# A change to a kernel

A Trainium2 kernel in raw Bass. Each change is traced through the code before it is run; then its result is given, and at the end why.

## The inputs

From the reference program:

~~~python
D_MODEL = 1024
BATCH = 1
SEQ = 1024
DEPTH = 1
PLE_DIM = 256
MLA_HEADS = 4
QK_NOPE_DIM = 128
QK_ROPE_DIM = 64
QK_HEAD_DIM = QK_NOPE_DIM + QK_ROPE_DIM
V_HEAD_DIM = 128
Q_LORA_RANK = 256
KV_LORA_RANK = 128
ROPE_THETA = 10000.0
MLA_WIDTH = MLA_HEADS * V_HEAD_DIM
Q_BLOCK = 128
MLSTM_HEADS = 4
MLSTM_HEAD_DIM = 128
MLSTM_WIDTH = MLSTM_HEADS * MLSTM_HEAD_DIM
CONV_WIDTH = 4
CHUNK = 64
D_MIX = MLA_WIDTH + MLSTM_WIDTH
IN_SIZES = (Q_LORA_RANK, KV_LORA_RANK, QK_ROPE_DIM, MLSTM_WIDTH, MLSTM_WIDTH, MLSTM_WIDTH, MLSTM_WIDTH, MLSTM_HEADS, MLSTM_HEADS)
D_IN = sum(IN_SIZES)
D_FF = ((8 * D_MODEL + 3 * 256 - 1) // (3 * 256)) * 256
EPS = 1e-6
N_MIXERS = 2
POOL_EXPAND = 2
D_POOL = POOL_EXPAND * D_MODEL
POOL_WINDOWS = (2, 4, 8, 16)
N_POOL_GROUPS = len(POOL_WINDOWS)
POOL_GROUP = D_POOL // N_POOL_GROUPS
HEAD_DIM = 64
N_HEADS = D_MODEL // HEAD_DIM
N_KV = 4
HPG = N_HEADS // N_KV
D_ATT = N_HEADS * HEAD_DIM
D_KV = N_KV * HEAD_DIM
N_BRANCH = 3
def setup_inputs(seed=0):
    out = dict(first_inputs(seed))
    for name, value in second_inputs(seed + 1).items():
        if name != "x":
            out[name + "_2"] = value
    return out
def setup_inputs(seed=0):
    import zlib
    import numpy as np
    out = dict(_drawn_inputs(seed))
    spreads = {}
    factors = {'q_norm': 5.979,
     'kv_norm': 3.629,
     'conv_b': 18.407,
     'gate_bias_i': 200.0,
     'ln_g_2': 21.896,
     'ln_b_2': 22.506,
     'pool_scale_2': 73.297,
     'mlstm_norm': 7.061}
    for name, (base, spread) in spreads.items():
        noise = np.random.default_rng([zlib.crc32(name.encode()), seed]).standard_normal(out[name].shape)
        drawn = base * np.exp(spread * noise) if base else spread * noise
        out[name] = __import__('jax').numpy.asarray(drawn.astype(out[name].dtype))
    for name, factor in factors.items():
        out[name] = (out[name] * factor).astype(out[name].dtype)
    return out
~~~

## The kernel

This version passes the check below. Parts that the changes do not touch are left out, as marked.

~~~python
from contextlib import ExitStack
import concourse.bass as bass
from concourse import mybir
F32 = mybir.dt.float32
F32R = mybir.dt.float32r
I32 = mybir.dt.int32
ACT = mybir.ActivationFunctionType
ALU = mybir.AluOpType
AX = mybir.AxisListType
P = 128
S = 1024
D = 1024
HALF = 512
TB = S // P
# ... lines 15 to 34 left out
ALPHA = 2.0 ** 0.25
# ... lines 36 to 39 left out
KB = 1024
# ... lines 41 to 48 left out
        self.sem, self.at = sem, 0
    def mark(self, instruction):
        instruction.then_inc(self.sem, 1)
        self.at = self.at + 1
# ... lines 53 to 57 left out
def build(nc, a, out):
    ctx = ExitStack()
    with ctx:
        def sem(name):
            return ctx.enter_context(nc.semaphore(name))
        Z = 200 * KB + 8000
        ARENA = Z + 15 * KB
        base = 1152
        ctx.enter_context(nc.sbuf_tensor("arena", [P, ARENA // 4], F32))
        def at(name, shape, offset, dt=F32):
            return nc.alloc_sbuf_tensor_at(name, shape, dt, offset=base + offset)
        A, B, C, E, M = 56 * KB, 120 * KB, 152 * KB, 184 * KB, 200 * KB
        SLOT = [0, 16 * KB, 32 * KB, C, C + 16 * KB]
        S2 = SLOT[2]
        w_hi = [at(f"w_hi{s}", [P, 2048], SLOT[s], F32R) for s in range(5)]
        w_lo = [at(f"w_lo{s}", [P, 2048], SLOT[s] + 8 * KB, F32R) for s in range(5)]
# ... lines 74 to 79 left out
        SPARE = M + 2560
        causal = at("causal", [P, P], SPARE)
        cols = at("cols", [P, 304], SPARE + 4224)
# ... lines 83 to 107 left out
        u_hi = at("u_hi", [P, KD, S], A, F32R)
        u_lo = at("u_lo", [P, KD, S], A + 32 * KB, F32R)
# ... lines 110 to 112 left out
        rot = at("rot", [P, S], SPARE)
        c_q = at("c_q", [P, 2, S], S2)
        c_kv = at("c_kv", [P, S], S2 + 8 * KB)
        c_q_hi = at("c_q_hi", [P, 2, S], SLOT[0], F32R)
        c_q_lo = at("c_q_lo", [P, 2, S], S2, F32R)
        c_kv_hi = at("c_kv_hi", [P, S], SLOT[0] + 8 * KB, F32R)
        c_kv_lo = at("c_kv_lo", [P, S], S2 + 8 * KB, F32R)
        k_pe = at("k_pe", [P, S], S2 + 12 * KB)
# ... lines 121 to 138 left out
        wq_hi = at("wq_hi", [P, 2, WQ], SLOT[0] + 12 * KB, F32R)
        wkv_hi = at("wkv_hi", [P, NOPE + VH], SLOT[0] + 12 * KB + 8 * WQ, F32R)
        q_n_hi = at("q_n_hi", [P, S], A, F32R)
        q_n_lo = at("q_n_lo", [P, S], SLOT[1], F32R)
        q_pe = at("q_pe", [P, S], A + 4 * KB)
        q_pe_lo = at("q_pe_lo", [P, S], A + 4 * KB, F32R)
        q_pe_hi = at("q_pe_hi", [P, S], SLOT[1] + 4 * KB, F32R)
        k_n_hi = at("k_n_hi", [P, S], A + 8 * KB, F32R)
        k_n_lo = at("k_n_lo", [P, S], SLOT[1] + 8 * KB, F32R)
        k_pe_hi = at("k_pe_hi", [P, S], A + 36 * KB, F32R)
        k_pe_lo = at("k_pe_lo", [P, S], SLOT[1] + 12 * KB, F32R)
        v_n = at("v_n", [P, TB, P], A + 12 * KB)
        probs = at("probs", [P, 2, S], A + 16 * KB)
        probs_t = at("probs_t", [P, TB, P], A + 24 * KB)
        mq_h = at("mq_h", [P, S], A + 28 * KB)
        mk_h = at("mk_h", [P, S], A + 32 * KB)
        r_b = at("r_b", [P, S], A + 40 * KB)
        h_nat = at("h_nat", [P, TB, P + 1], A + 44 * KB)
        sink = at("sink", [P, P], A + 44 * KB + 4 * TB * (P + 1))
        O1 = A + 49 * KB
# ... lines 159 to 167 left out
        x_blk = at("x_blk", [P, D], SLOT[1])
        h1_blk = at("h1_blk", [P, D], SLOT[1] + 4 * KB)
        f_blk = at("f_blk", [P, D], SLOT[1] + 8 * KB)
        ffn_gain = at("ffn_gain", [P, D], SLOT[1] + 12 * KB)
        post_gain = at("post_gain", [P, D], SPARE)
        f_part = [[(at(f"f_hi{k}{n}", [P, 4, HALF], A + 32 * KB * n + 16 * KB * k, F32R),
                    at(f"f_lo{k}{n}", [P, 4, HALF], A + 32 * KB * n + 16 * KB * k + 8 * KB, F32R))
# ... lines 175 to 177 left out
                 for i, o in enumerate(f_sum_at)]
        f_raw = [at(f"fs_raw{i}", [P, 4, HALF], o + 8 * KB) for i, o in enumerate(f_sum_at)]
        f_raw.append(at("fs_raw3", [P, 4, HALF], C))
        f_sum.append(f_part[0][1])
        f_tmp = at("f_tmp", [P, 4, HALF], C + 16 * KB)
        y = at("y", [P, TB, D], B)
        f_copy = at("f_copy", [P, 4, HALF], C)
        silu_g = at("silu_g", [P, 4, HALF], C + 8 * KB)
        hid = at("hid", [P, 4, HALF], C + 16 * KB)
        raw_w = [stage, at("raw_w1", [P, 2, 1024], SLOT[1])]
        w_sum = [at("w_sum0", [P, 4, HALF], SLOT[1] + 8 * KB), at("w_sum1", [P, 4, HALF], C + 24 * KB)]
        ring_at = [4 * KB * i for i in range(4)] + [S2 + 4 * KB * i for i in range(4)]
        ring = [(at(f"ring_hi{i}", [P, HALF], o, F32R), at(f"ring_lo{i}", [P, HALF], o + 2 * KB, F32R))
                for i, o in enumerate(ring_at)]
        hid_in = [at("hid_in0", [P, 4, HALF], A), at("hid_in1", [P, 4, HALF], A + 24 * KB)]
        hid_hi = [at("hid_hi0", [P, 2, S], E, F32R), at("hid_hi1", [P, 2, S], A + 8 * KB, F32R)]
        hid_lo = [at("hid_lo0", [P, 2, S], E + 8 * KB, F32R), at("hid_lo1", [P, 2, S], A + 16 * KB, F32R)]
        p_nat = at("p_nat", [P, TB, PLE], C)
        p_hi = at("p_hi", [P, 2, S], S2, F32R)
        p_lo = at("p_lo", [P, 2, S], S2 + 8 * KB, F32R)
        junk2 = at("junk2", [P, D], C + 8 * KB)
        h1_in = at("h1_in", [P, TB, D], A + 32 * KB)
        ffn_post_gain = at("ffn_post_gain", [P, D], SPARE)
        pp = at("pp", [P, KD, S], C)
        h2_hi = at("h2_hi", [P, KD, S], A, F32R)
        h2_lo = at("h2_lo", [P, KD, S], A + 32 * KB, F32R)
        sig = at("sig", [P, 2, HALF], S2 + 12 * KB)
# ... lines 205 to 215 stand in the diff
        u_row = [at("u_row0", [P, W1], Z + 8320), at("u_row1", [P, W1], C + 8 * KB + 8 * W1)]
        z_buf = at("z_buf", [P, 4, HALF], C)
        win = at("win", [P, 2, W1], C + 8 * KB)
        y2 = at("y2", [P, TB, D], A + 32 * KB)
        m_in = at("m_in", [P, 4, S], B)
        z_in = at("z_in", [P, 2, 4, HALF], B + 16 * KB)
        m_lo = at("m_lo", [P, 4, S], A, F32R)
        m_hi = at("m_hi", [P, 4, S], A + 16 * KB, F32R)
        g_hi = at("g_hi", [P, 4, S], C, F32R)
        g_lo = at("g_lo", [P, 4, S], C + 16 * KB, F32R)
        gt = at("gt", [P, 2, HALF], Z)
        ln_gain = at("ln_gain", [P, D], E)
        ln_bias = at("ln_bias", [P, D], E + 4 * KB)
        ln_sink = at("ln_sink", [P, D], E + 8 * KB)
        ln_dev = at("ln_dev", [P, 2, D], Z + 4 * KB)
        ps = ctx.enter_context(nc.psum_tensor("ps", [P, 8, HALF], F32))
        psf = ps[:].rearrange("p b n -> p (b n)")
        gate_dram = nc.dram_tensor("gate_rows", [4, HEADS, S], F32, kind="Internal").ap()
        h1_dram = nc.dram_tensor("h1_rows", [S, D], F32, kind="Internal").ap()
        x3_dram = nc.dram_tensor("x3_rows", [S, D], F32, kind="Internal").ap()
        m_dram = nc.dram_tensor("m_rows", [8, P, 2 * S], F32, kind="Internal").ap()
        z_dram = nc.dram_tensor("z_rows", [8, P, 4 * HALF], F32, kind="Internal").ap()
        hid_dram = nc.dram_tensor("hid_rows", [FG, P, 4 * HALF], F32, kind="Internal").ap()
        row_sd = sem("row_sd")
        rows_full = sem("rows_full")
        rows_hi = sem("rows_hi")
        rows_split = sem("rows_split")
# ... lines 243 to 286 left out
        pg_full, sig_ready, x3_ready, x3_hi_ready, x3_split = map(sem, (
            "pg_full", "sig_ready", "x3_ready", "x3_hi_ready", "x3_split"))
        out_full, y2_added, out_tile_used = map(sem, ("out_full", "y2_added", "out_tile_used"))
        xr_full, xr_ready, xr_stored, xr_last = map(sem, ("xr_full", "xr_ready", "xr_stored", "xr_last"))
        xs_ready, xs_hi_ready, xs_split = map(sem, ("xs_ready", "xs_hi_ready", "xs_split"))
        c11_ready, pm_ready, zs_ready, z_stored = map(sem, ("c11_ready", "pm_ready", "zs_ready", "z_stored"))
        m_stored = [sem("m_stored0"), sem("m_stored1")]
        m_back = [sem("m_back0"), sem("m_back1")]
        z_back, y2_in = sem("z_back"), sem("y2_in")
        pm_hi_ready, pm_split = sem("pm_hi_ready"), sem("pm_split")
        grp_full, gt_ready, g_hi_ready, g_split = map(sem, ("grp_full", "gt_ready", "g_hi_ready", "g_split"))
        ln_mean, ln_shift, ln_normed, ln_gained, out_ready, pool_rows_ready, out_stored = map(sem, (
            "ln_mean", "ln_shift", "ln_normed", "ln_gained", "out_ready", "pool_rows_ready", "out_stored"))
        dve_own = Chain(sem("dve_own"))
        act_own = Chain(sem("act_own"))
        T_OUT, T_PLE, T_PG, T_POOL = 10, 14, 15, 19
        def k_rows(w):
            return w.rearrange("(k p) n -> p k n", p=P)
        w_in, w_out, w_gate, w_up, w_down = a["w_in"][0], a["w_out"][0], a["w_gate"][0], a["w_up"][0], a["w_down"][0]
        w_pp, w_pg = a["w_ple_proj"][0], a["w_ple_gate"][0]
        pw_in, pw_grp, pw_out = a["pool_w_in_2"][0], a["pool_w_grp_2"][0], a["pool_w_out_2"][0]
        def half_cols(w, h, c0):
            return k_rows(w)[:, 4 * h:4 * h + 4, bass.ds(c0, 256)]
        def half_rows(w, h, r0):
            return w[bass.ds(r0 + P * h, P), :]
        def wcols(s, k, m):
            c = k * 256 + m * P
            return w_hi[s][:, c:c + P], w_lo[s][:, c:c + P]
        N_QUADS = 2 * FG - 2
        POOL_QUADS = 16
# ... lines 317 to 323 stand in the diff
            return 8 + 7 * q + (4 * FG if isinstance(q, int) and q >= N_QUADS else 0)
        PHASE = (1, 3, 2, 0)
        def pool_col(q):
# ... lines 327 to 333 stand in the diff
            r = 0 if t < 2 else (t - 1) % 2
            return raw_w[r][:, k, :].rearrange("p (k n) -> p k n", k=4)[:, :, c * P:(c + 1) * P]
        def raw_landed(t):
            return 32 if t == 0 else 32 * (t // 2) if t % 2 == 0 else 32 * ((t - 1) // 2 + 2)
        def score_bank(i):
            return 6 * HALF if i < 4 else P if i == 4 else 0
        slot_of = (0, 2, 4, 3)
        def msplit_at(t, e):
            return (1 + t + 2 * e if t < 2 else 2 * t + e + 1)
        def sp_program(sp):
            def load(t, sources):
                for h in range(2):
                    sp.wait_ge(parted[h], t)
                    src, view = sources(h)
                    sp.dma_start(view, src).then_inc(staged[h], 16)
            def cols_tile(w, c0):
                return lambda h: (half_cols(w, h, c0), stage[:, h, :].rearrange("p (k n) -> p k n", k=4))
            def rows_tile(w, r0):
                return lambda h: (half_rows(w, h, r0), stage[:, h, :])
            def x_rows(t):
                sp.dma_start(x_nat[:, t, :], a["x"][0, t * P:(t + 1) * P, :]).then_inc(rows_in[t], 16)
            def column(dst, src):
                sp.dma_start(dst, src, **SMALL).then_inc(cols_in, 16)
            src, view = zip(*(cols_tile(w_in, 0)(h) for h in range(2)))
            for t in range(2):
                x_rows(t)
            for h in range(2):
# ... lines 361 to 475 left out
                rows = h1_dram[2 * b * P:2 * (b + 1) * P, :].rearrange("(t p) n -> p t n", p=P)
                sp.dma_start(h1_in[:, 2 * b:2 * b + 2, :], rows).then_inc(rows_in[b], 16)
            sp.wait_ge(quad_summed, 4 * N_QUADS)
            sp.dma_start(p_nat[:], a["p"][0, 0].rearrange("(t p) c -> p t c", p=P)).then_inc(p_in, 16)
            down_loads(3, 1)
            with sp.Fori(2, 5, 1) as i:
                for e in range(2):
                    down_loads(2 * i + e, e)
            down_loads(FG - 1, 0)
            sp.wait_ge(w_split, 7 * N_QUADS + 8 + 4 * FG - 4)
            load(T_PLE, rows_tile(w_pp, 0))
            def grp_load(g):
                grp = pw_grp.rearrange("g c d -> (g c) d")
                load(T_POOL + 3 * g, lambda h: (
                    grp[GW * PHASE[g] + 256 * h:GW * PHASE[g] + 256 * h + 256, :].rearrange("(k p) n -> p k n", p=P),
                    stage[:, h, :].rearrange("p (k n) -> p k n", k=2)))
            def m_load(g):
                for e in range(2):
                    sp.dma_start(m_in[:, 2 * e:2 * e + 2, :].rearrange("p c n -> p (c n)"), m_dram[2 * g + e]).then_inc(m_back[e], 16)
            def z_load(g):
                for e in range(2):
                    sp.dma_start(z_in[:, e, :, :].rearrange("p b n -> p (b n)"), z_dram[2 * g + e]).then_inc(z_back, 16)
            load(T_PG, cols_tile(w_pg, 0))
            for j in range(1, 4):
                load(T_PG + j, cols_tile(w_pg, 256 * j))
            for h in range(2):
                sp.wait_ge(parted[h], T_POOL)
# ... lines 503 to 514 stand in the diff
                    if q < POOL_QUADS:
                        sp.wait_ge(w_split, blocks_split(N_QUADS + q - 2) + 7)
                        load_raw(q % 2, raw_cols(q % 2, pw_in, pool_col(q)))
                if i == 7:
                    sp.wait_ge(w_split, blocks_split(LAST_Q) + 7)
                    grp_load(0)
                    for c in range(2):
                        sp.wait_ge(m_stored[c], 16 * 2)
                    sp.wait_ge(prod_full, quad_full(LAST_Q, 0))
                    m_load(0)
                for c in range(2):
                    sp.wait_ge(pm_ready, 2 * i + c + 1)
                    sp.dma_start(m_dram[i][:, c * S:(c + 1) * S], u_row[c][:, HALO:W1]).then_inc(m_stored[c], 16)
                if i == 7:
                    sp.wait_ge(z_stored, 16 * 2)
                    sp.wait_ge(prod_full, quad_full(LAST_Q, 4))
                    z_load(0)
                sp.wait_ge(zs_ready, 4 * i + 4)
                sp.dma_start(z_dram[i], z_buf[:].rearrange("p b n -> p (b n)")).then_inc(z_stored, 16)
            def out_load(g, r):
# ... lines 535 to 541 stand in the diff
            out_load(0, 1)
            for c in range(2):
                sp.wait_ge(m_stored[c], 16 * 8)
            sp.wait_ge(z_stored, 16 * 8)
            for g in range(1, GROUPS):
                grp_load(g)
                sp.wait_ge(pm_split, 4 * g)
                m_load(g)
                sp.wait_ge(gt_ready, 8 * g)
                z_load(g)
                out_load(g, 0)
                out_load(g, 1)
            sp.dma_start(ln_gain[:], a["ln_g_2"][0].partition_broadcast(P)).then_inc(gains_in, 16)
            sp.dma_start(ln_bias[:], a["ln_b_2"][0].partition_broadcast(P)).then_inc(gains_in, 16)
            for t in STORE_ORDER:
                earlier = sum(e < t for e in POOL_BIAS)
                if t in POOL_BIAS:
                    sp.wait_ge(pool_rows_ready, earlier + 1)
                else:
                    sp.wait_ge(out_ready, t - earlier + 1)
                sp.dma_start(out[0, t * P:(t + 1) * P, :], y2[:, t, :]).then_inc(out_stored, 16)
            sp.wait_ge(out_stored, 16 * TB)
        def half(n):
            return slice(n * HALF, (n + 1) * HALF)
        def pool_program(pool):
            g = nc.gpsimd
            own = Chain(consts)
# ... lines 569 to 734 left out
            pool.wait_ge(pg_full, 4)
            part(T_PG + 2, 0, landed(T_PG + 2))
            pool.wait_ge(pg_full, 8)
            part(T_PG + 3, 1, landed(T_PG + 3))
            pool.wait_ge(raw_in[0], pool_landed(0))
            pool.wait_ge(pg_full, 12)
            pool.wait_ge(w_summed, 4 * N_QUADS + 4)
            for o in FIRST_ORDER:
                src = wblock(3, o // 6, 0 if o == 0 else 1) if o in (0, 4, 6) else w_sum_first[:, SUM_OF[o], :]
                split_block(o, src)
            pool.wait_ge(xs_split, 3)
# ... lines 746 to 774 left out
        def pe_program(pe):
# ... lines 776 to 891 left out
            def scores(h, s):
# ... lines 893 to 897 left out
                for c0, c1 in ((0, min(edge, (i + 1) * P)), (edge, (i + 1) * P)):
# ... lines 899 to 903 left out
                    for j, (q, k) in enumerate(passes):
                        last = mm(psf[:, o + c0:o + c1], q[:, blk], k[:, cs], start=(j == 0), stop=(j == 5))
                        if j == 0 and c1 == (i + 1) * P:
                            mm(psf[:, o + i * P:o + c1], ident_r[:], causal_r[:], start=False, stop=False)
                last.then_inc(s_full, 1)
            def probs_transposed(h, s):
# ... lines 910 to 914 left out
                for j in range(Q_ORDER[s] + 1):
                    last = tr(psf[:, 1024 + j * P:1024 + (j + 1) * P],
# ... lines 917 to 1017 left out
            def whole_quad(bank0, slot0, order, first):
                for b in order:
# ... lines 1020 to 1026 left out
                    for k in range(KD):
# ... lines 1028 to 1030 left out
                        terms.append((w_h[:, cs], w_l[:, cs], f_h[:, k % 4, :], f_l[:, k % 4, :]))
# ... lines 1032 to 1116 left out
                          w_lo[1][:, k * 1024 + m * P:k * 1024 + (m + 1) * P],
                          p_hi[:, k, ts], p_lo[:, k, ts]) for k in range(2)]
                three(ps[:, j % 4, :], terms).then_inc(pp_full, 1)
                if j in H2_AFTER:
                    h2_transposed(H2_AFTER[j])
            def x3_rows(t):
                b = ROW_BANK[t]
                for k in range(KD):
                    last = tr(ps[:, b + k // 4, (k % 4) * P:(k % 4 + 1) * P], x_raw[:, k, t * P:(t + 1) * P], ident[:])
                last.then_inc(xr_full, 1)
            pe.wait_ge(rows_split, 32 + 2 * TB)
            for i in range(4):
                tile_ready(T_PG + i)
                for j in range(4):
                    b = 4 * (i % 2) + j
                    if i == 0:
                        pe.wait_ge(pp_taken, 12 + j + 1)
                    if i >= 2:
                        pe.wait_ge(sig_ready, 4 * (i - 2) + j + 1)
                    proj_t(b, i % 2, j % 2, j // 2, h2_hi, h2_lo).then_inc(pg_full, 1)
                    if i == 3 and j == 2:
                        pe.wait_ge(sig_ready, 12)
                        pe.wait_ge(x3_ready, 14)
                        x3_rows(0)
                        x3_rows(1)
            pe.wait_ge(sig_ready, 14)
            x3_rows(2)
# ... lines 1144 to 1150 stand in the diff
                    x3_rows(3)
# ... lines 1152 to 1169 stand in the diff
            pe.wait_ge(xr_ready, 8)
            quad(N_QUADS + 1, 4, x_factors)
            for i in range(1, 8):
                q = N_QUADS + 2 * i
                pe.wait_ge(c11_ready, i)
                pe.wait_ge(quad_summed, 4 * q - 4)
                quad(q, 0, x_factors)
                pe.wait_ge(zs_ready, 4 * i)
                pe.wait_ge(quad_summed, 4 * q)
                quad(q + 1, 4, x_factors)
            for g in range(GROUPS):
                n8, n16 = 8 * g, 16 * g
                tile_ready(T_POOL + 3 * g)
                s = (1 + 3 * g) % 2
                if g == 0:
                    pe.wait_ge(c11_ready, 8)
                    pe.wait_ge(quad_summed, 4 * LAST_Q)
                    for k in range(4):
                        pe.wait_ge(pm_split, k + 1)
                        for m in range(4):
                            c = k * 512 + m * P
                            x_h, x_l = m_hi[:, k, 0:HALF], m_lo[:, k, 0:HALF]
                            mm(ps[:, m, :], w_hi[s][:, c:c + P], x_h, start=(k == 0), stop=False)
                            mm(ps[:, m, :], w_hi[s][:, c:c + P], x_l, start=False, stop=False)
                            last = mm(ps[:, m, :], w_lo[s][:, c:c + P], x_h, start=False, stop=(k == 3))
                            if k == 3:
                                last.then_inc(grp_full, 1)
# ... lines 1197 to 1210 left out
                for hf in range(2):
                    for r in range(2):
# ... lines 1213 to 1216 left out
                        for j in range(8 * hf, 8 * hf + 8):
# ... lines 1218 to 1223 left out
                            for k in range(2):
                                ts, c = slice(t * P, (t + 1) * P), k * 1024 + n * HALF
                                terms.append((g_hi[:, 2 * r + k, ts], g_lo[:, 2 * r + k, ts],
# ... lines 1227 to 1232 left out
        def act_program(act):
# ... lines 1234 to 1236 left out
            def x_norm(t):
                act.wait_ge(rows_in[t], 16)
                act_own.do(act, f(junk0[:], x_nat[:, t, :], ACT.Square, accum_out=stat_a[:, t:t + 1]))
                f(stat_b[:, t:t + 1], stat_a[:, t:t + 1], ACT.Sqrt, bias=EPS, scale=1.0 / D).then_inc(row_sd, 1)
# ... lines 1241 to 1243 left out
            for q in range(TB // 2):
                x_norm(2 * q)
                x_norm(2 * q + 1)
                for t in (2 * q, 2 * q + 1):
                    for j in range(2):
                        act.wait_ge(rows_full, 2 * t + j + 1)
                        f(u_hi[:, 4 * j:4 * j + 4, t * P:(t + 1) * P],
                          ps[:, 4 + 2 * (t % 2) + j, :].rearrange("p (k n) -> p k n", k=4),
                          ACT.Copy).then_inc(rows_hi, 1)
            act.wait_ge(rot_ang, 1)
            f(rot[0:64, :], ang[0:64, :], ACT.Sin, scale=0.5).then_inc(rot_sin, 1)
# ... lines 1255 to 1257 left out
            for n in range(2):
                for m in range(2):
                    act.wait_ge(in_full, 2 * n + m + 1)
                    f(c_q[:, m, half(n)], ps[:, 2 * n + m, :], ACT.Copy).then_inc(in_taken, 1)
            for n in range(2):
                act.wait_ge(in_full, 5 + n)
                f(c_kv[:, half(n)], ps[:, 4 + n, :], ACT.Copy).then_inc(in_taken, 1)
            for n in range(2):
                act.wait_ge(in_full, 7 + n)
                b = 6 + n
                f(k_pe[0:64, half(n)], ps[0:64, b, :], ACT.Copy)
                f(k_pe[64:96, half(n)], ps[32:64, b, :], ACT.Copy)
                f(k_pe[96:P, half(n)], ps[0:32, b, :], ACT.Copy)
                f(i_row[:, half(n)], ps[64:64 + HEADS, b, :], ACT.Copy)
                f(f_row[:, half(n)], ps[96:96 + HEADS, b, :], ACT.Copy).then_inc(in_taken, 1)
            act.wait_ge(gates_abs, 1)
            act_own.do(act, f(e_row[:], e_row[:], ACT.Exp, scale=-1.0))
            f(e_row[:], e_row[:], ACT.Ln, bias=1.0).then_inc(gates_log, 1)
            act.wait_ge(kpe_prod, 1)
            f(k_tmp[0:64, :], k_pe[64:P, :], ACT.Copy).then_inc(kpe_shift, 1)
            def raw_rows(c):
                for n in range(2):
# ... lines 1280 to 1283 left out
                    f(raw[:, c % 2, CONV - 1 + n * HALF:CONV - 1 + (n + 1) * HALF], ps[:, q % 8, :],
                      ACT.Copy).then_inc(in_taken, 1)
# ... lines 1286 to 1291 left out
            act_own.do(act, f(e_row[:], m_row[:], ACT.Exp, scale=-1.0))
# ... lines 1293 to 1295 left out
            f(k_pe[64:P, :], k_pe[0:64, :], ACT.Copy).then_inc(act_head, 1)
# ... lines 1297 to 1301 left out
            for j in range(4):
# ... lines 1303 to 1305 left out
                f(sd[:, half(j % 2)], ps[:, j, :], ACT.Sqrt, bias=EPS, scale=1.0 / width).then_inc(in_taken, 1)
            act.wait_ge(gates_spilled, 64)
            for q in range(28, 36):
                act.wait_ge(in_full, q + 1)
                t, c = 2 * (q % 4), 2 * P * ((q - 28) // 4)
                f(m_v[:, t:t + 2, c:c + 2 * P], ps[:, q % 8, :].rearrange("p (t n) -> p t n", t=2),
                  ACT.Copy).then_inc(in_taken, 1)
# ... lines 1313 to 1320 left out
            def head_copies(h, first=False):
# ... lines 1322 to 1324 left out
                f(mq_h[:], m_qk[:, bass.ds(h, 1), :], ACT.Copy).then_inc(mqkv_ready, 1)
                f(mk_h[:], m_qk[:, bass.ds(h + 4, 1), :], ACT.Copy, scale=MH_SCALE).then_inc(mqkv_ready, 1)
            def copy_values(h, first=False):
                if not first:
                    act.wait_ge(cn_full, 8 * h)
                f(vo[:, :, 0:P], m_v[:, :, bass.ds(h * P, P)], ACT.Copy).then_inc(mqkv_ready, 1)
            def take_queries(h):
                for j in (0, 1):
                    act.wait_ge(up_full, 8 * h + j + 1)
                    f(q_n_hi[:, half(j)], ps[:, j, :], ACT.Copy, scale=QK_SCALE).then_inc(up_taken, 1)
            def take_keys_values(h):
                for j in (0, 1):
                    act.wait_ge(up_full, 8 * h + j + 5)
                    f(k_n_hi[:, half(j)], ps[:, (7, 4)[j], :], ACT.Copy).then_inc(up_taken, 1)
                for j in (0, 1):
                    act.wait_ge(up_full, 8 * h + j + 7)
                    f(v_n[:, 4 * j:4 * j + 4, :], ps[:, 2 + j, :].rearrange("p (t n) -> p t n", t=4),
                      ACT.Copy).then_inc(up_taken, 1)
            def take_chunk_rows(h):
                for j in range(2):
                    act.wait_ge(mk_full, 2 * h + j + 1)
                    f(k_nat[:, 4 * j:4 * j + 4, :], ps[:, j, :].rearrange("p (t n) -> p t n", t=4),
                      ACT.Copy).then_inc(mk_nat, 1)
            def take_probs_t(h, s):
# ... lines 1349 to 1352 left out
                f(probs_t[:, 0:i + 1, :], psf[:, 1024:1024 + (i + 1) * P].rearrange("p (t n) -> p t n", n=P),
                  ACT.Copy).then_inc(pt_taken, 1)
            def take_out(h, s):
                i = Q_ORDER[s]
                act.wait_ge(o_full, 8 * h + s + 1)
                f(mix[:, bass.ds(h, 1), i * P:(i + 1) * P], ps[:, 4, 0:P], ACT.Copy).then_inc(o_taken, 1)
# ... lines 1359 to 1367 left out
            def head_steps(h):
                chunk_weights(h, 0)
                for s in range(TB):
# ... lines 1371 to 1374 left out
                    f(k_w[:, w, :], k_nat[:, s, :], ACT.Copy, scale=d_t[:, w, P - 1:P]).then_inc(kw_ready, 1)
# ... lines 1376 to 1381 left out
                    f(probs[:, w, 0:(i + 1) * P], psf[:, o:o + (i + 1) * P], ACT.Exp, bias=neg_max[:, i:i + 1],
# ... lines 1383 to 1389 left out
            def finish_head(h):
                act.wait_ge(hvar_ready, h + 1)
                f(sd8, var8, ACT.Sqrt, bias=EPS, scale=1.0 / P).then_inc(act_head, 1)
# ... lines 1393 to 1418 left out
            def take_f(t):
                for j in range(2):
                    act.wait_ge(rows_full, 16 + 2 * t + j + 1)
                    f(f_part[j][t // 4][0][:, :, (t % 4) * P:(t % 4 + 1) * P],
                      ps[:, 4 + 2 * (t % 2) + j, :].rearrange("p (k n) -> p k n", k=4),
                      ACT.Copy).then_inc(rows_hi, 1)
            for t in range(TB):
# ... lines 1426 to 1430 left out
                act_own.do(act, f(h1_blk[:], psf[:, b * HALF:(b + 2) * HALF], ACT.Square,
                                  accum_out=stat_a[:, t:t + 1]))
                f(stat_b[:, t:t + 1], stat_a[:, t:t + 1], ACT.Sqrt, bias=EPS, scale=1.0 / D).then_inc(sd1_ready, 1)
# ... lines 1434 to 1437 left out
                f(stat_d[:, t:t + 1], stat_c[:, t:t + 1], ACT.Sqrt, bias=EPS, scale=1.0 / D).then_inc(sd2_ready, 1)
# ... lines 1439 to 1441 left out
            for k in range(4):
                act.wait_ge(fs_raw, 3 * k + 3)
                for i in (1, 0, 2):
                    f(f_sum[i][0][:, k, :], f_raw[i][:, k, :], ACT.Copy).then_inc(fs_hi_ready, 1)
# ... lines 1446 to 1449 left out
            f(f_sum[3][0][:], f_raw[3][:], ACT.Copy).then_inc(fs_hi_ready, 1)
            def copy_products(q, bank0, copies):
                for j, o in enumerate((0, 2, 3)):
                    act.wait_ge(prod_full, quad_full(q, o))
                    f(copies[:, j, :], ps[:, bank0 + bank_of[o], :], ACT.Copy).then_inc(prod_copied, 1)
            def silu_quad(q, bank0, dst, done):
                act.wait_ge(quad_summed, 4 * q + 2)
                f(dst[:, 3, :], dst[:, 3, :], ACT.Silu).then_inc(done, 1)
                act.wait_ge(prod_full, quad_full(q, 4))
                f(dst[:, 0, :], ps[:, bank0, :], ACT.Silu).then_inc(done, 1)
                for j, b in enumerate((2, 1)):
                    act.wait_ge(quad_summed, 4 * q + 3 + j)
                    f(dst[:, b, :], dst[:, b, :], ACT.Silu).then_inc(done, 1)
# ... lines 1463 to 1478 left out
            def hid_part(j, r):
                for b in range(4):
                    f(hid_hi[r][:, b % 2, half(b // 2)], hid_in[r][:, b, :], ACT.Copy).then_inc(hid_hi_ready, 1)
# ... lines 1482 to 1494 left out
            def h2_norm(t):
                act.wait_ge(y_added, 16 * FG - 16 + 2 * t + 2)
                act_own.do(act, f(junk2[:], y[:, t, :], ACT.Square, accum_out=stat_a[:, t:t + 1]))
                f(stat_b[:, t:t + 1], stat_a[:, t:t + 1], ACT.Sqrt, bias=EPS, scale=1.0 / D).then_inc(row_sd, 1)
            def h2_part(t):
                for j in range(2):
                    act.wait_ge(rows_full, 32 + 2 * t + j + 1)
                    f(h2_hi[:, 4 * j:4 * j + 4, t * P:(t + 1) * P],
                      ps[:, 4 + 2 * (t % 2) + j, :].rearrange("p (k n) -> p k n", k=4),
                      ACT.Copy).then_inc(rows_hi, 1)
            for t in range(TB - 1):
                h2_norm(t)
            for j in range(4):
                act.wait_ge(pt2_full, j + 1)
                f(p_hi[:, j // 2, half(j % 2)], ps[:, j, :], ACT.Copy).then_inc(p_hi_ready, 1)
            h2_norm(TB - 1)
            h2_part(0)
            h2_part(1)
            act.wait_ge(down_full, 16 * FG)
            for j in range(16):
                act.wait_ge(pp_full, j + 1)
                f(pp[:, j // 2, half(j % 2)], ps[:, j % 4, :], ACT.Copy).then_inc(pp_taken, 1)
                if j in H2_AFTER:
                    h2_part(H2_AFTER[j])
            act.wait_ge(rows_ready, 16 + TB)
            def x3_part(j):
                act.wait_ge(x3_ready, j + 1)
                m, n = 2 * (j // 4) + j % 2, (j // 2) % 2
# ... lines 1523 to 1563 stand in the diff
                if g:
                    act.wait_ge(grp_full, 8 * g)
                for k in range(4):
                    if k % 2 == 0:
                        act.wait_ge(m_back[k // 2], 16 * g + 16)
                    f(m_hi[:, k, :], m_in[:, k, :], ACT.Copy).then_inc(pm_hi_ready, 1)
            for i in range(8):
# ... lines 1571 to 1577 stand in the diff
                    act.wait_ge(m_stored[0], 16 * i)
                act.wait_ge(prod_full, quad_full(q, 4))
                f(u_row[0][:, HALO:HALO + HALF], ps[:, 0, :], ACT.Copy).then_inc(c11_ready, 1)
                act.wait_ge(quad_summed, 4 * q + 2)
                copy_products(q + 1, 4, x_copy)
                if i:
                    act.wait_ge(z_stored, 16 * i)
                if i == 7:
                    pool_rows_hi(0)
                silu_quad(q + 1, 4, z_buf, zs_ready)
            for g in range(GROUPS):
                for j in range(8):
                    act.wait_ge(gt_ready, 8 * g + j + 1)
                    if g and j == 0:
                        act.wait_ge(out_full, 16 * g)
                    elif j == 0:
                        act.wait_ge(m_stored[1], 16 * 8)
                        act.wait_ge(z_stored, 16 * 8)
                    f(g_hi[:, j % 4, half(j // 4)], gt[:, j % 2, :], ACT.Copy).then_inc(g_hi_ready, 1)
                if g + 1 < GROUPS:
                    pool_rows_hi(g + 1)
            for t in range(TB):
                act.wait_ge(ln_mean, t + 1)
                act_own.do(act, f(ln_sink[:], y2[:, t, :], ACT.Square, bias=neg_mean[:, t:t + 1],
                                  accum_out=stat_a[:, t:t + 1]))
                f(stat_b[:, t:t + 1], stat_a[:, t:t + 1], ACT.Sqrt, bias=LN_EPS, scale=1.0 / D).then_inc(row_sd, 1)
                if t < TB - LN_LAST:
                    act.wait_ge(ln_shift, t + 1)
                    f(y2[:, t, :], y2[:, t, :], ACT.Identity, bias=shift[:, t:t + 1],
                      scale=stat_c[:, t:t + 1]).then_inc(ln_normed, 1)
        def dve_program(dve):
# ... lines 1609 to 1724 left out
            def row_maxima(h, s):
# ... lines 1726 to 1728 left out
                v.tensor_reduce(neg_max[:, i:i + 1], psf[:, o:o + (i + 1) * P], AX.X, ALU.max, negate=True).then_inc(nm_ready, 1)
# ... lines 1730 to 1770 left out
            def norm_head(h):
# ... lines 1772 to 1774 left out
                scale = h_scale.rearrange("p (t n) -> p t n", n=1).to_broadcast([P, TB, P])
                v.tensor_tensor(h_nat[:, :, 0:P], h_nat[:, :, 0:P], scale, ALU.mult).then_inc(hs_ready, 1)
# ... lines 1777 to 1815 left out
            for t in range(TB):
# ... lines 1817 to 1819 left out
                v.scalar_tensor_tensor(h1_blk[:], psf[:, b * HALF:(b + 2) * HALF], stat_e[:, t:t + 1], post_gain[:],
# ... lines 1821 to 1965 left out
            def x3_low(j):
                i, m, n = X3_SPLIT.index(j), 2 * (j // 4) + j % 2, (j // 2) % 2
                dve.wait_ge(x3_hi_ready, i + 1)
                x_h, x_l = x_part[m // 4, n]
                v.tensor_tensor(x_l[:, m % 4, :], x_raw[:, m, half(n)], x_h[:, m % 4, :].bitcast(F32),
                                ALU.subtract).then_inc(x3_split, 1)
            for j in range(16):
                if j == 12:
                    dve.wait_ge(raw_in[0], pool_landed(0))
                    block_sums(N_QUADS, w_sum_first, 3)
                m, n = 2 * (j // 4) + j % 2, (j // 2) % 2
                o = (slice(None), m, half(n))
                dve.wait_ge(sig_ready, j + 1)
                own.do(dve, v.tensor_tensor(x_raw[o], sig[:, j % 2, :], x_raw[o], ALU.mult))
                own.do(dve, v.tensor_tensor(x_raw[o], x_raw[o], h2_lo[o].bitcast(F32), ALU.add))
                v.tensor_tensor(x_raw[o], x_raw[o], h2_hi[o].bitcast(F32), ALU.add).then_inc(x3_ready, 1)
                if j - 1 in X3_SPLIT:
                    x3_low(j - 1)
            dve.wait_ge(pg_full, 16)
            dve.wait_ge(x3_ready, 16)
            def x_sums(i, k):
                if i == 0:
                    ins = v.tensor_tensor(xs_raw[0][:, k, :], x_raw[:, k, half(1)], x_raw[:, k, half(0)], ALU.subtract)
                elif i == 1:
                    ins = v.tensor_tensor(xs_raw[1][:, k, :], x_raw[:, 4 + k, half(1)], xs_raw[0][:, k, :], ALU.subtract)
                elif i == 2:
                    ins = v.tensor_tensor(xs_raw[2][:, k, :], x_raw[:, 4 + k, half(1)], x_raw[:, k, half(1)], ALU.subtract)
# ... lines 1993 to 2022 stand in the diff
                width, src, reach = WINDOWS[PHASE[i // 2]], u_row[c], 1
                for step in range(PHASE[i // 2] + 1):
                    dst = win[:, (step + c * (PHASE[i // 2] + 1)) % 2, :]
                    own.do(dve, v.tensor_tensor(dst[:, reach * 2 - 1:W1], src[:, reach * 2 - 1:W1],
                                                src[:, reach - 1:W1 - reach], ALU.add))
                    src, reach = dst, reach * 2
                first = slice(HALO, HALO + width)
                own.do(dve, v.scalar_tensor_tensor(src[:, first], src[:, first], float(width), inv_count[:, 0:width],
                                                   ALU.mult, ALU.mult))
                v.scalar_tensor_tensor(u_row[c][:, HALO:W1], src[:, HALO:W1], 1.0 / width, u_row[c][:, HALO:W1],
                                       ALU.mult, ALU.subtract).then_inc(pm_ready, 1)
            def pool_rows_lo(g, k):
                dve.wait_ge(pm_hi_ready, 4 * g + k + 1)
                v.tensor_tensor(m_lo[:, k, :], m_in[:, k, :], m_hi[:, k, :].bitcast(F32), ALU.subtract).then_inc(pm_split, 1)
            def first_rows_lo():
                for k in range(4):
                    pool_rows_lo(0, k)
            rows = [u_row[b % 2][:, HALO + HALF * (b // 2):HALO + HALF * (b // 2 + 1)] for b in range(4)]
            for i in range(8):
                q = N_QUADS + 2 * i
                if i:
                    for c in range(2):
                        dve.wait_ge(m_stored[c], 16 * i)
                quad_sums(q, 0, x_copy, rows, None if i == 7 else lambda: pool_sums(2 * i + 2))
                dve.wait_ge(c11_ready, i + 1)
                dve.wait_ge(quad_summed, 4 * q + 4)
                window_rows(i, 0)
# ... lines 2050 to 2156 left out
~~~

## The check

Each version is built for the chip and then run in the instruction-level simulator with its race detector on. The run must end, and the outputs must be finite and agree with the reference within bounds. A version can fail by a data race, a semaphore race, a deadlock, NaN or inf, wrong values, a read of memory that it has not written, or a refusal by the build. The simulator fills memory that was never written with NaN and refuses most reads of bytes that still belong to an earlier tile.

## Change 1, to the kernel above

~~~diff
--- before.py
+++ after.py
@@ -205,11 +205,13 @@
         x_raw = pp
         x_part = {(k, n): (at(f"x_hi{k}{n}", [P, 4, HALF], o, F32R), at(f"x_lo{k}{n}", [P, 4, HALF], o + 8 * KB, F32R))
                   for (k, n), o in (((0, 0), B), ((1, 0), B + 16 * KB), ((1, 1), E))}
-        x_sum = [(at(f"xs_hi{i}", [P, 4, HALF], A + 16 * KB * i, F32R),
-                  at(f"xs_lo{i}", [P, 4, HALF], A + 16 * KB * i + 8 * KB, F32R)) for i in range(4)]
-        xs_raw = [at(f"xs_raw{i}", [P, 4, HALF], A + 16 * KB * i + 8 * KB) for i in range(4)]
+        xs_at = (A, A + 32 * KB, A + 16 * KB, A + 48 * KB)
+        xs_raw = [at(f"xs_raw{i}", [P, 4, HALF], xs_at[i] + 8 * KB) for i in range(3)]
+        xs_raw.append(xs_raw[1])
+        x_sum = [(at(f"xs_hi{i}", [P, 4, HALF], xs_at[i], F32R),
+                  at(f"xs_lo{i}", [P, 4, HALF], xs_at[(0, 3, 2, 1)[i]] + 8 * KB, F32R)) for i in range(4)]
         x_row = [at(f"x_row{i}", [P, D], o) for i, o in enumerate(
-            (SPARE, Z + 8320, SLOT[1], SLOT[1] + 4 * KB, SLOT[1] + 8 * KB, SLOT[1] + 12 * KB))]
+            (SPARE, Z + 8320, SLOT[1] + 8 * KB, SLOT[1] + 12 * KB, S2 + 12 * KB))]
         w_sum_first = at("w_sum_first", [P, 4, HALF], Z)
         x_copy = at("x_copy", [P, 4, HALF], Z)
         W1 = HALO + S
@@ -317,7 +319,7 @@
         LAST_Q = N_QUADS + POOL_QUADS - 1
         ORDER = (0, 1, 2, 3, 4, 5, 6)
         bank_of = (0, 1, 2, 3, 0, 2, 3)
-        FIRST_ORDER = (0, 4, 1, 2, 3, 5, 6)
+        FIRST_ORDER = (0, 4, 1, 2, 5, 3, 6)
         def quad_full(q, o):
             return 7 * q + (FIRST_ORDER.index(o) if isinstance(q, int) and q == N_QUADS else o) + 1
         def blocks_split(q):
@@ -327,7 +329,6 @@
             return GW * PHASE[q // 4] + 256 * (q // 2 % 2) + DP * (q % 2)
         def pool_landed(q):
             return 32 * ((17, 16)[q % 2] + q // 2 + 1)
-        SUM_ORDER = (0, 1, 3, 2)
         ROW_BANK = (0, 2, 4, 6, 4, 6, 2, 4)
         X3_SPLIT = [j for j in range(16) if not (j < 8 and j % 4 >= 2)]
         def wblock(t, c, k):
@@ -503,12 +504,12 @@
             load_raw(0, raw_cols(0, pw_in, pool_col(0)))
             def x3_store(t, done):
                 sp.wait_ge(xr_ready, t + 1)
-                sp.dma_start(x3_dram[t * P:(t + 1) * P, :], x_row[t % 6][:]).then_inc(done, 16)
-            for t in range(6):
+                sp.dma_start(x3_dram[t * P:(t + 1) * P, :], x_row[t % 5][:]).then_inc(done, 16)
+            for t in range(3):
                 x3_store(t, xr_stored)
-            sp.wait_ge(xr_stored, 16 * 6)
+            sp.wait_ge(pg_full, 16)
             load_raw(1, raw_cols(1, pw_in, pool_col(1)))
-            for t in range(6, TB):
+            for t in range(3, TB):
                 x3_store(t, xr_last)
             for i in range(8):
                 for q in (2 * i + 2, 2 * i + 3):
@@ -535,7 +536,7 @@
                 load(T_POOL + 3 * g + 1 + r, rows_tile(pw_out, GW * PHASE[g] + 256 * r))
             sp.wait_ge(prod_full, quad_full(LAST_Q, 6))
             out_load(0, 0)
-            sp.wait_ge(xr_last, 32)
+            sp.wait_ge(xr_last, 80)
             for b in range(4):
                 rows = x3_dram[2 * b * P:2 * (b + 1) * P, :].rearrange("(t p) n -> p t n", p=P)
                 sp.dma_start(y2[:, 2 * b:2 * b + 2, :], rows).then_inc(y2_in, 16)
@@ -1144,7 +1145,7 @@
             x_factors = (x_part[0, 0], x_sum[1], x_sum[0], x_sum[2], x_part[1, 0], x_part[1, 1], x_sum[3])
             def x_sums(o):
                 if o == 0:
-                    pe.wait_ge(x3_split, 11)
+                    pe.wait_ge(x3_split, 4)
                     pe.wait_ge(xr_ready, 1)
                 if o == 4:
                     pe.wait_ge(sig_ready, 16)
@@ -1152,18 +1153,19 @@
                     pe.wait_ge(x3_ready, 16)
                     pe.wait_ge(xr_ready, 3)
                     x3_rows(4)
+                    pe.wait_ge(x3_split, 10)
                 if o == 1:
                     for t in (5, 6, 7):
                         pe.wait_ge(xr_ready, t - 1)
                         x3_rows(t)
-                if o in (1, 2):
-                    pe.wait_ge(xs_split, o)
+                    pe.wait_ge(xs_split, 1)
                 if o == 2:
                     pe.wait_ge(xr_ready, 7)
+                    pe.wait_ge(xs_split, 2)
+                if o == 5:
+                    pe.wait_ge(x3_split, 12)
                 if o == 3:
                     pe.wait_ge(xs_split, 3)
-                if o == 5:
-                    pe.wait_ge(x3_split, 12)
                 if o == 6:
                     pe.wait_ge(xs_split, 4)
             quad(N_QUADS, 0, x_factors, FIRST_ORDER, x_sums)
@@ -1523,41 +1525,42 @@
                 f(x_part[m // 4, n][0][:, m % 4, :], x_raw[:, m, half(n)], ACT.Copy).then_inc(x3_hi_ready, 1)
             def take_row(t):
                 act.wait_ge(xr_full, t + 1)
-                if t == 6:
-                    act.wait_ge(xr_stored, 16 * 6)
+                if t == 4:
+                    act.wait_ge(x3_ready, 16)
+                if t == 5:
+                    act.wait_ge(xr_stored, 16 * 3)
                 b = ROW_BANK[t]
-                f(x_row[t % 6][:], psf[:, b * HALF:(b + 2) * HALF], ACT.Copy, scale=ALPHA).then_inc(xr_ready, 1)
+                f(x_row[t % 5][:], psf[:, b * HALF:(b + 2) * HALF], ACT.Copy, scale=ALPHA).then_inc(xr_ready, 1)
             for j in range(16):
                 act.wait_ge(pg_full, j + 1)
                 if j >= 2:
                     act.wait_ge(x3_ready, j - 1)
-                if j == 15:
-                    take_row(0)
-                    take_row(1)
                 f(sig[:, j % 2, :], ps[:, j % 8, :], ACT.Sigmoid).then_inc(sig_ready, 1)
                 if j in X3_SPLIT and j < 15:
                     x3_part(j)
+            take_row(0)
+            take_row(1)
             take_row(2)
-            def x_sum_hi(j):
-                i = SUM_ORDER[j]
+            def x_sum_hi(i):
                 for k in range(4):
-                    act.wait_ge(xs_ready, 4 * j + k + 1)
+                    act.wait_ge(xs_ready, 4 * i + k + 1)
                     f(x_sum[i][0][:, k, :], xs_raw[i][:, k, :], ACT.Copy).then_inc(xs_hi_ready, 1)
             act.wait_ge(w_split, blocks_split(N_QUADS) + 7)
             act.wait_ge(prod_full, quad_full(N_QUADS, 0))
             f(x_copy[:, 0, :], ps[:, 0, :], ACT.Copy).then_inc(prod_copied, 1)
             take_row(3)
             take_row(4)
+            x3_part(15)
             x_sum_hi(0)
             x_sum_hi(1)
             take_row(5)
             take_row(6)
             take_row(7)
             x_sum_hi(2)
-            x3_part(15)
-            x_sum_hi(3)
             def later_copies(q, bank0):
                 for j, o in ((1, 2), (2, 3)):
+                    if o == 3:
+                        x_sum_hi(3)
                     act.wait_ge(prod_full, quad_full(q, o))
                     f(x_copy[:, j, :], ps[:, bank0 + o, :], ACT.Copy).then_inc(prod_copied, 1)
             def pool_rows_hi(g):
@@ -1571,7 +1574,7 @@
                 q = N_QUADS + 2 * i
                 if i == 0:
                     later_copies(q, 0)
-                    act.wait_ge(xr_last, 32)
+                    act.wait_ge(xr_last, 80)
                 else:
                     act.wait_ge(quad_summed, 4 * q - 2)
                     copy_products(q, 0, x_copy)
@@ -1993,30 +1996,28 @@
                 else:
                     ins = v.tensor_tensor(xs_raw[3][:, k, :], x_raw[:, 4 + k, half(0)], xs_raw[1][:, k, :], ALU.subtract)
                 ins.then_inc(xs_ready, 1)
-            for j in range(3):
-                if j:
-                    dve.wait_ge(xs_ready, 4 * j)
+            def x_sum_lo(i):
+                dve.wait_ge(xs_hi_ready, 4 * i + 4)
+                v.tensor_tensor(x_sum[i][1][:], xs_raw[i][:], x_sum[i][0][:].bitcast(F32), ALU.subtract).then_inc(xs_split, 1)
+            for i in range(2):
+                dve.wait_ge(xs_ready, 4 * i)
                 for k in range(4):
-                    x_sums(SUM_ORDER[j], k)
-            def x_sum_lo(j):
-                i = SUM_ORDER[j]
-                dve.wait_ge(xs_hi_ready, 4 * j + 4)
-                v.tensor_tensor(x_sum[i][1][:], xs_raw[i][:], x_sum[i][0][:].bitcast(F32), ALU.subtract).then_inc(xs_split, 1)
-            dve.wait_ge(xs_ready, 12)
+                    x_sums(i, k)
+            x3_low(15)
             x_sum_lo(1)
             x_sum_lo(0)
             for k in range(4):
                 x_sums(2, k)
-            dve.wait_ge(xs_ready, 16)
+            x_sum_lo(2)
+            dve.wait_ge(xs_split, 1)
+            for k in range(4):
+                x_sums(3, k)
             x_sum_lo(3)
-            x_sum_lo(2)
-            x3_low(15)
             def pool_sums(q):
                 dve.wait_ge(raw_in[q % 2], pool_landed(q))
                 block_sums(N_QUADS + q, w_sum[q % 2], 3 - q % 2)
-            dve.wait_ge(xr_full, TB)
             pool_sums(1)
-            dve.wait_ge(xr_last, 32)
+            dve.wait_ge(xr_last, 80)
             for c in range(2):
                 own.do(dve, v.memset(u_row[c][:, 0:HALO], 0.0))
             def window_rows(i, c):
~~~

### Trace

1. Hunks in order.
- Layout: `xs_at`, `xs_raw[3]` aliased to `xs_raw[1]`, `x_sum` low halves moved, and `x_row` cut from six buffers to five, the fifth at `S2 + 12 * KB`.
- `FIRST_ORDER` becomes (0,4,1,2,5,3,6). `SUM_ORDER` goes.
- SP: three stores on `xr_stored`, a wait for `pg_full` 16, `load_raw(1)`, then five stores on `xr_last`. The later SP wait becomes 80.
- PE hook: waits on `x3_split` 4, 10 and 12 and on `xs_split`, rearranged.
- ACT: `take_row(0)` and `take_row(1)` leave the sigmoid loop, the row waits change, `x3_part(15)` moves earlier, and `x_sum_hi(3)` sits between two product copies. The `xr_last` wait is 80.
- DVE: sums and low halves reordered, `xr_full` wait removed, `xr_last` 80.

2. Sum buffers. Raws 0, 1, 2 are at A+8K, A+40K, A+24K, and raw 3 is at A+40K. Highs are at A, A+32K, A+16K, A+48K. Lows are at A+8K, A+56K, A+24K, A+40K. Does raw 3 destroy something live? Raw 1 is read by ACT `x_sum_hi(1)` and by DVE `x_sum_lo(1)`. The latter waits for `xs_hi_ready` 8, and `dve.wait_ge(xs_split, 1)` precedes `x_sums(3, k)`. The first `xs_split` increment is `x_sum_lo(1)`, on in-order DVE. Low 1 lives apart at A+56K, so PE may still read it. Raw 0 is read by `x_sums(1, k)` after `xs_ready` 4, and `x_sum_lo(0)` overwrites it only after `xs_hi_ready` 8. That order holds.

3. These bytes held `h2_hi` and `h2_lo`. DVE keeps its waits for `pg_full` 16 and `x3_ready` 16 before the first sum, and ACT's high writes follow `xs_ready`. No h2 reader is left.

4. Factors against waits. `X3_SPLIT` is 0,1,4,5,8..15. Product 0 uses `x_part[0, 0]`, made by j=0,1,4,5: count 4. Product 4 uses part (1,0), j=8,9,12,13, the last being the tenth: count 10. Product 5 uses part (1,1), ending at j=15: count 12. The `xs_split` order is sums 1, 0, 2, 3. Products 1, 2, 3, 6 use sums 1, 0, 2, 3 and wait for 1, 2, 3, 4. Every count matches.

5. PSUM. Row banks are 0,2,4,6,4,6,2,4, two banks each.
- Product 0 in bank 0 waits for `xr_ready` 1.
- Row 4 (banks 4,5) waits for 3, row 5 (6,7) for 4, row 6 (2,3) for 5, row 7 (4,5) for 6.
- Product 2 in bank 2 waits for 7, and quad `N_QUADS + 1` in banks 4.. waits for 8.
- The new order keeps 2 before 5 in bank 2 and 3 before 6 in bank 3. ACT copies 2, then 3. The waits inside `quad` are left out.

6. Is there a cycle? ACT finishes the sigmoids and rows 0..2. PE needs `xr_ready` 1, then 3. Product 0 is copied, and rows 3 and 4 come from the product 4 hook. `x3_part(15)` frees DVE's `x3_low(15)`. Sums 0 and 1 were already issued, so ACT passes both high parts and reaches `take_row(5)`. That needs `xr_stored` 48, which SP's first three stores give. Row 7 needs `xr_ready` 6. `x_sum_hi(2)` gives `xs_hi_ready` 12, which frees `x_sum_lo(2)` and then sums 3. `x_sum_hi(3)` waits only for those. SP issues all five later stores before anything it waits on from the next quads, so 80 is reachable. The printed waits form no cycle.

7. Removed `dve.wait_ge(xr_full, TB)`. `pool_sums(1)` writes `w_sum[1]` at C+24K, which is `x_raw` rows 6 and 7, read by PE's row transposes. ACT passed `take_row(7)`, hence `xr_full` 8, before `x_sum_hi(2)`, and DVE waited for `xs_hi_ready` 12 and 16. `x3_part(15)` is earlier on ACT. The chain replaces the wait.

8. `load_raw(1)` now lands in SLOT[1]..+8K before rows 3..7 are stored. Old tenants there were `w_hi[1]`, closed by `pg_full` 16, and the old `x_row` 2 and 3, which have moved to +8K and +12K. Even-numbered `w_sum[0]` at +8K is written by `pool_sums(2)`, after DVE's `xr_last` 80. Safe.

9. Row buffers. Row 5 reuses buffer 0, row 6 buffer 1, row 7 buffer 2, all after `xr_stored` 48, which covers rows 0..2. Row 3 keeps buffer 3 and row 4 keeps buffer 4. Buffer 4 is at S2+12K, over `sig`. The wait for `x3_ready` 16 in `take_row(4)` closes the `sig` readers.

10. Who writes S2+12K next? `ring_at` ends with S2+12K, so `ring[7]` is exactly `x_row[4]`, 4 KiB. Pool fills ring slots with split blocks. For quad `N_QUADS` it starts after `pg_full` 12, while `sig` is live for j=12..15, so those seven blocks must sit in slots 0..6. A ring of eight leaves slot 7 for quad `N_QUADS + 1`.

11. What holds Pool back there? After the seven blocks comes `pool.wait_ge(xs_split, 3)`. The third increment is `x_sum_lo(2)`, behind `xs_hi_ready` 12, hence behind `take_row(7)` and `xr_stored` 48. That proves rows 0..2 stored and row 4 written, but not row 4's DMA finished reading: that store increments `xr_last`. The raw data's landing proves nothing either, since `load_raw(1)` is issued before store 4 and the Trainium skill's DMA page says completion is not FIFO per issuing engine. Reusing slots through `prod_full` of quad `N_QUADS` gives no `xr_last` edge either.

12. The 80 waits are on SP, ACT and DVE. DVE runs `pool_sums(1)` before its own, so Pool's wait for those sums does not inherit it. No printed Pool line waits for `xr_last`. Pool's lines after the `xs_split` wait are left out, so the slot assignment is inferred, not read.

13. Weighing. Arithmetic, counts, PSUM banks and liveness hold. The riskiest access is row 4's store from S2+12K against Pool's write of `ring[7]` for quad `N_QUADS + 1`, with no printed line ordering them. The race detector would be expected to report this as unordered even if the store usually finishes first. The doubt is the hidden slot mapping and Pool waits. The forecast is a data race.

Verdict before the run: it fails with a data race (chance of passing: 42 in 100).

### Result

The version passed the check. It also gave the right result on a Trainium2 chip.

## Why change 1 passed

A near version failed with a data race:

~~~text
RaceCondition: Single-core race (core 0)
WRITE(m_hi_227) without proper synchronization with prior op READ(xs_lo3_211) which is PE instruction #7662, but this WRITE is only synchronized with PE instructions through #7636.
Prior Instruction I-8221 :  PE Matmult out=[dt.float32@ps_set+3584:[[4096, 128], [1, 512]]] in=[dt.float32r@xs_lo3_211_set:[[2048, 128], [1, 512]], dt.float32r@ring_hi6_175_set:[[512, 128], [1, 128]]] start_tensor_calc=False stop_tensor_calc=False tile_size=(128, 128) tile_position=(0, 0) 
[cut]
~~~

From that version to this one:

~~~diff
--- before.py
+++ after.py
@@ -206,5 +206,5 @@
         x_part = {(k, n): (at(f"x_hi{k}{n}", [P, 4, HALF], o, F32R), at(f"x_lo{k}{n}", [P, 4, HALF], o + 8 * KB, F32R))
                   for (k, n), o in (((0, 0), B), ((1, 0), B + 16 * KB), ((1, 1), E))}
-        xs_at = [A + 16 * KB * i for i in range(4)]
+        xs_at = (A, A + 32 * KB, A + 16 * KB, A + 48 * KB)
         xs_raw = [at(f"xs_raw{i}", [P, 4, HALF], xs_at[i] + 8 * KB) for i in range(3)]
         xs_raw.append(xs_raw[1])
~~~

The easiest place to break was the hand-over of the sum buffers to the last stage. `m_hi` is 16 KiB at `A + 16 * KB`. ACT writes it in `pool_rows_hi(0)` at `i == 7`, after `copy_products(q + 1, 4, x_copy)` has waited for products 0, 2 and 3 of `LAST_Q`. Products 4, 5 and 6 may still be running.

`xs_at = (A, A + 32 * KB, A + 16 * KB, A + 48 * KB)` puts only `x_sum[2]` there, high at A+16K and low at A+24K. In `x_factors` that is product 3, already finished. `x_sum[3]`, read by product 6, has its high at A+48K and low at A+40K.

In the near version the permuted low index gave `xs_lo3` the bytes `xs_at[1] + 8 * KB` = A+24K, inside `m_hi`. The message names exactly that pair: a write of `m_hi` against a PE read of `xs_lo3`. Output offset 3584 is bank 7, so likely product 6 of `LAST_Q` (bank0 4, `bank_of[6]` 3), with PE synchronised only through #7636.

`m_lo` covers only `x_sum[0]`, product 2. `y2` over A+32K onward follows SP's wait for `quad_full(LAST_Q, 6)`. The deciding rule, that ACT's wait covers PE only up to product 3, comes from the code, and the message confirms it. The new version also gave the right result on the chip.

The trace in hindsight. The forecast rested on step 10: "A ring of eight leaves slot 7 for quad `N_QUADS + 1`". No printed line shows that. Pool's slot choice for quad `N_QUADS + 1` is left out, so steps 11 to 13 built a race on an assumed write to `ring[7]`. The near message, seen only afterwards, likely shows product 6 of the odd quad `LAST_Q` reading `ring_hi6`. An odd quad starting in slot 7 and wrapping would have its seventh block in slot 5. No race on `x_row[4]` was reported in the passing version.

Step 3 checked only the earlier tenants `h2_hi` and `h2_lo`. No step visited the later ones, `m_hi`, `m_lo` and `y2`, although `at("m_hi", [P, 4, S], A + 16 * KB, F32R)`, the product order in `x_factors` and the wait in `copy_products` were enough to test the new layout. That was the risky place.

To carry over. When operand buffers are permuted inside a reused region, list the next tenants of each new address and check that the wait before each tenant's first write covers the last product that reads those bytes. A slot mapping that is not printed should not be made the finding.
